# A change to a kernel

A Trainium2 kernel in Tile for eight cores. Each change is traced through the code before it is run; then its result is given, and at the end why.

## The inputs

From the reference program:

~~~python
D_MODEL = 2048
BATCH = 1
SEQ = 256
DEPTH = 1
CTX_LEN = 256
GRID_W = 64
HEAD_DIM = 64
N_Q_HEADS = D_MODEL // (2 * HEAD_DIM)
N_KV_HEADS = N_Q_HEADS // 4
ATTN_WIDTH = N_Q_HEADS * HEAD_DIM
KV_WIDTH = N_KV_HEADS * HEAD_DIM
POOL_WINDOWS = (2, 4, 8, 16)
POOL_GROUPS = len(POOL_WINDOWS)
POOL_WIDTH = D_MODEL - ATTN_WIDTH
POOL_GROUP_DIM = POOL_WIDTH // POOL_GROUPS
MIX_WIDTH = ATTN_WIDTH + POOL_WIDTH
IN_WIDTH = ATTN_WIDTH + 2 * KV_WIDTH + POOL_WIDTH
D_FF = 4 * D_MODEL
WINDOW = 128
BLOCK = 128
ROPE_BASE = 10000.0
N_MOD = 6
EPS = 1e-6
NEG_INF = -1e30
kernel_name = "hymba_style_window_gqa_pool_diffusion_block"
_drawn_inputs = setup_float32
def setup_float32(seed: int = 0) -> dict:
    key = jax.random.key(0)
    ks = jax.random.split(key, 18)
    f32 = jnp.float32
    nrm = lambda k, shape, s: jax.random.normal(k, shape, f32) * s
    return {
        "x": nrm(ks[0], (BATCH, SEQ, D_MODEL), 1.0),
        "c": nrm(ks[1], (BATCH, D_MODEL), 1.0),
        "ctx": nrm(ks[2], (BATCH, CTX_LEN, D_MODEL), 1.0),
        "c_ctx": nrm(ks[3], (D_MODEL,), 1.0),
        "norm_attn_w": 1.0 + nrm(ks[4], (DEPTH, D_MODEL), 0.02),
        "norm_mlp_w": 1.0 + nrm(ks[5], (DEPTH, D_MODEL), 0.02),
        "w_ada": nrm(ks[6], (DEPTH, D_MODEL, N_MOD * D_MODEL), 0.5 * D_MODEL ** -0.5),
        "b_ada": nrm(ks[7], (DEPTH, N_MOD * D_MODEL), 0.02),
        "w_in": nrm(ks[8], (DEPTH, D_MODEL, IN_WIDTH), D_MODEL ** -0.5),
        "attn_sink": nrm(ks[9], (DEPTH, N_Q_HEADS), 1.0),
        "pool_w": nrm(ks[10], (DEPTH, POOL_GROUPS, POOL_GROUP_DIM, POOL_GROUP_DIM), POOL_GROUP_DIM ** -0.5),
        "pool_scale": 1.0 + nrm(ks[11], (DEPTH, POOL_WIDTH), 0.1),
        "w_out": nrm(ks[12], (DEPTH, MIX_WIDTH, D_MODEL), MIX_WIDTH ** -0.5),
        "w_mlp_up": nrm(ks[13], (DEPTH, D_MODEL, D_FF), D_MODEL ** -0.5),
        "w_mlp_down": nrm(ks[14], (DEPTH, D_FF, D_MODEL), D_FF ** -0.5),
        "final_norm_w": 1.0 + nrm(ks[15], (D_MODEL,), 0.02),
    }
def setup_float32(seed=0):
    import zlib
    import numpy as np
    out = dict(_drawn_inputs(seed))
    spreads = {}
    factors = {'ctx': 3.62,
     'norm_attn_w': 8.0,
     'norm_mlp_w': 5.816,
     'attn_sink': 8.0,
     'pool_scale': 2.756,
     'final_norm_w': 2.762}
    for name, (base, spread) in spreads.items():
        noise = np.random.default_rng([zlib.crc32(name.encode()), seed]).standard_normal(out[name].shape)
        drawn = base * np.exp(spread * noise) if base else spread * noise
        out[name] = __import__('jax').numpy.asarray(drawn.astype(out[name].dtype))
    for name, factor in factors.items():
        out[name] = (out[name] * factor).astype(out[name].dtype)
    return out
def setup_inputs():
    return {k: jnp.asarray(v).astype(jnp.bfloat16) for k, v in setup_float32(0).items()}
~~~

## The kernel

This version passes the check below.

~~~python
import numpy as np
import ml_dtypes
import concourse.bass as bass
from concourse import mybir
BF = mybir.dt.bfloat16
H16 = mybir.dt.float16
F32 = mybir.dt.float32
ALU = mybir.AluOpType
ACTF = mybir.ActivationFunctionType
AX = mybir.AxisListType
ALL8 = ("core_a", "core_b", "hbm")
PAIR = ("core_a", "core_b")
EPS = 1e-6
def input_shard_spec():
    return {
        "x": (None, None, ALL8),
        "ctx": (None, None, ALL8),
        "norm_attn_w": (None, ALL8),
        "norm_mlp_w": (None, ALL8),
        "w_in": (None, ALL8, None),
        "attn_sink": (None, ALL8),
        "pool_w": (None, PAIR, None, None),
        "pool_scale": (None, PAIR),
        "w_out": (None, None, ALL8),
        "w_mlp_up": (None, None, ALL8),
        "w_mlp_down": (None, ALL8, None),
    }
def _tables():
    bf = ml_dtypes.bfloat16
    ident = np.eye(128, dtype=np.float32)
    rot = np.zeros((128, 128), np.float32)
    for m in range(128):
        d = m % 32
        if d < 16:
            rot[m + 16, m] = -1.0
        else:
            rot[m - 16, m] = 1.0
    q = np.arange(128)
    mask0 = np.where(q[None, :] > q[:, None], -1e30, 0.0).astype(np.float32)
    mask1 = np.where(q[None, :] < q[:, None], -1e30, 0.0).astype(np.float32)
    tb = np.concatenate([ident, mask0, mask1], axis=1).astype(bf)
    t = np.arange(256)
    inv = 10000.0 ** (-np.arange(0, 32, 2, dtype=np.float32) / np.float32(32))
    inv = inv.astype(np.float32)
    ang = np.zeros((128, 256), np.float32)
    for p in range(128):
        d = p % 64
        pos = (t // 64) if d < 32 else (t % 64)
        ang[p] = pos.astype(np.float32) * inv[d % 16]
    dup = np.zeros((128, 128), np.float32)
    for m in range(128):
        dup[m % 64, m] = 1.0
    t16 = np.concatenate([ident, rot, dup, np.cos(ang), np.sin(ang)], axis=1).astype(np.float16)
    pm = np.zeros((8, 128, 256), np.float32)
    for r in range(8):
        g, h = r // 2, r % 2
        w = (2, 4, 8, 16)[g]
        lo = np.clip(t - w // 2, 0, 256)
        hi = np.clip(t - w // 2 + w, 0, 256)
        s = np.arange(256)[:, None]
        P = ((s >= lo[None]) & (s < hi[None])) / (hi - lo)[None].astype(np.float64)
        P = P - np.eye(256)
        pm[r, :, 0:128] = P[h * 128 : h * 128 + 128, h * 128 : h * 128 + 128]
        halo = P[120:136, h * 128 : h * 128 + 128].copy()
        tok = np.arange(120, 136)
        halo[(tok // 128) == h] = 0
        pm[r, :, 128:256] = np.tile(halo, (8, 1))
    tl = np.zeros((128, 392), np.float32)
    for p in range(128):
        tl[p, 7 + (p % 16) * 8] = 1.0
        tl[p, 136 + (p % 16) * 8 + p // 16] = 1.0
    for j in range(8):
        tl[j, 264 + j : 392 : 8] = 1.0
    ms = np.zeros((128, 128), np.float32)
    for k in range(128):
        ms[k, (k // 8) * 8 : (k // 8) * 8 + 8] = 1.0
    return tb, t16, pm.astype(np.float16), tl.astype(bf), ms
def kernel(tc, ins, outs):
    nc = tc.nc
    tb_np, t16_np, pm_np, tl_np, ms_np = _tables()
    tb_d = nc.inline_tensor(tb_np, name="t_tb")
    t16_d = nc.inline_tensor(t16_np, name="t_t16")
    pm_d = nc.inline_tensor(pm_np, name="t_pm")
    tl_d = nc.inline_tensor(tl_np, name="t_tl")
    ms_d = nc.inline_tensor(ms_np, name="t_ms")
    sync, act, dve, pe = nc.sync, nc.scalar, nc.vector, nc.tensor
    wada = ins["w_ada"][0].rearrange("(p k) (g c) -> p k g c", p=128, g=6)
    SH_A, SC_A, G_A, SH_M, SC_M, G_M = range(6)
    SYNC = mybir.DependencyInfo(mybir.DependencyClass.Sync, mybir.DependencyReason.DATA)
    loads = []
    def ld(out, in_, gate=None, depth=3, track=True):
        i = sync.dma_start(out=out, in_=in_)
        if depth and len(loads) >= depth:
            tc.add_manual_dep(i.ins, loads[-depth].ins.name, SYNC, reason="pace")
        if gate is not None:
            tc.add_manual_dep(i.ins, gate.ins.name, SYNC, reason="gate")
        if track:
            loads.append(i)
        return i
    with tc.sbuf_pool(name="main", bufs=1) as mp, tc.psum_pool(name="ps", bufs=8) as pp, tc.manual_schedule():
        def ps(name, dt=F32):
            return pp.tile([128, 512 if dt == F32 else 1024], dt, tag="ps", name=name)
        tb = mp.tile([128, 384], BF, name="tb")
        t16 = mp.tile([128, 896], H16, name="t16")
        pm = mp.tile([128, 256], H16, name="pm")
        pw = mp.tile([128, 2, 256], BF, name="pw")
        cc_raw = mp.tile([128, 2, 16], BF, name="cc_raw")
        vrow = mp.tile([1, 2306], BF, name="vrow")
        ones = mp.tile([128, 128], BF, name="ones")
        ident = tb[:, 0:128]
        ident16, rotT, dup16 = t16[:, 0:128], t16[:, 128:256], t16[0:64, 256:384]
        cosT, sinT = t16[:, 384:640], t16[:, 640:896]
        wout = mp.tile([128, 16, 256], BF, name="wout")
        wup = [mp.tile([128, 16, 256], BF, name=f"wup{i}") for i in range(4)]
        aT = [mp.tile([128, 8, 128], BF, name=f"aT{h}") for h in range(2)]
        mT = mp.tile([128, 8, 2, 128], BF, name="mT")
        zall = [mp.tile([128, 8, 2, 128], BF, name="zall0"), mp.tile([128, 8, 2, 130], BF, name="zall1")]
        ssall = [mp.tile([8, 128], F32, name=f"ssall{h}") for h in range(2)]
        e0d = mp.tile([128, 8, 4], F32, name="e0d")
        x1r = mp.tile([128, 2, 256], BF, name="x1r")
        gmb = mp.tile([128, 8, 256], BF, name="gmb")
        r4 = [[mp.tile([128, 512], BF, name=f"r4_{h}_{n}") for n in range(4)] for h in range(2)]
        fin = [mp.tile([128, 8, 256], BF, name=f"fin{h}") for h in range(2)]
        xT = mp.tile([128, 2, 256], BF, name="xT")
        mod = mp.tile([128, 6, 2, 2], F32, name="mod")
        vcol = mp.tile([128, 8], F32, name="vcol")
        sC = mp.tile([128, 16, 2], BF, name="sC")
        early = tc.sbuf_pool(name="early", bufs=1)
        ep = early.__enter__()
        xc = ep.tile([128, 4, 256], BF, name="xc")
        win_kv = ep.tile([128, 2, 512], BF, name="win_kv")
        win_q = ep.tile([128, 2, 1024], BF, name="win_q")
        win_u = ep.tile([128, 2, 1024], BF, name="win_u")
        sk = ep.tile([64, 4, 2, 512], H16, name="sk")
        sq = ep.tile([128, 8, 256], H16, name="sq")
        sv = ep.tile([128, 4, 2, 4, 64], H16, name="sv")
        su = ep.tile([128, 4, 2, 256], H16, name="su")
        suh = ep.tile([16, 4, 2, 256], H16, name="suh")
        rk = ep.tile([64, 8, 512], H16, name="rk")
        rq = ep.tile([128, 8, 256], H16, name="rq")
        rv = ep.tile([128, 8, 256], H16, name="rv")
        ru = ep.tile([128, 8, 256], H16, name="ru")
        rb = ep.tile([128, 8, 5], F32, name="rb")
        ruh = ep.tile([128, 256], H16, name="ruh")
        ld(xc[:, 0:2, :], ins["x"][0].rearrange("(t p) f -> p t f", p=128), depth=0)
        pid = sync.partition_id()
        act.dma_start(out=xc[:, 2:4, :], in_=ins["ctx"][0].rearrange("(t p) f -> p t f", p=128))
        wt = mp.tile([128, 512], BF, name="wt")
        epst = mp.tile([128, 1], F32, name="epst")
        dve.memset(epst[:], EPS)
        dve.memset(wt[:], 0.0)
        dve.memset(ones[:], 1.0)
        onef = mp.tile([1, 1], F32, name="onef")
        dve.memset(onef[:], 1.0)
        dmy = mp.tile([128, 4], F32, name="dmy")
        act.activation(dmy[:, 3:4], epst[:], ACTF.Exp)
        act.dma_start(out=cc_raw[:, 0, :], in_=ins["c"][0].rearrange("(p k) -> p k", p=128))
        act.dma_start(out=cc_raw[:, 1, :], in_=ins["c_ctx"].rearrange("(p k) -> p k", p=128))
        act.dma_start(out=tb[:], in_=tb_d[:, :])
        winv = ins["w_in"][0].rearrange("(k p) c -> p k c", p=128)
        ada = {}
        def load_ada(kind, gate=None, depth=3, halves=(0, 1)):
            for hf in halves:
                t = mp.tile([128, 8, 256], BF, tag="ada", bufs=6, name=f"ada{kind}_{hf}")
                ld(t[:], wada[:, hf * 8 : hf * 8 + 8, kind, bass.ds(pid * 256, 256)], gate=gate, depth=depth)
                ada[kind, hf] = t
        def warm(n, name):
            pw_ = ps(f"warm_{name}")
            for _ in range(n):
                pe.matmul(pw_[:], lhsT=wt[:, 0:128], rhs=wt[:], start=True, stop=True)
        G = [list(range(8))]
        shared = [e0d, rk, rq, rv, ru, ruh, rb, mT, x1r, gmb] + aT + zall + ssall + r4[0] + r4[1] + fin
        coll = tc.collective(replica_groups=G, shared_outs=[t[:] for t in shared], sems=30)
        cl = coll.__enter__()
        semi = iter(cl.sems)
        def send(dst, src, pat, rep=True, **kw):
            s = next(semi)
            k = dict(repeat=pat) if rep else dict(rearrange=pat)
            inc = cl.remote_dma_broadcast_einops(dst, src, remote_sem=s, **k, **kw)
            cl.wait_inc(s, inc, acquire=[dst])
        ss = mp.tile([128, 4], F32, name="ss")
        junk = mp.tile([128, 256], BF, name="junk")
        junkd = mp.tile([128, 256], F32, name="junkd")
        ec = mp.tile([128, 32], F32, name="ec")
        for t in range(2):
            dve.scalar_tensor_tensor(junkd[:], xc[:, t, :], 1.0, xc[:, t, :], ALU.mult, ALU.mult, accum_out=ss[:, t : t + 1])
        for t in range(2, 4):
            ss_last = act.activation(junk[:], xc[:, t, :], ACTF.Square, accum_out=ss[:, t : t + 1])
        send(e0d[:], ss[:], "R p f -> S p R f")
        act.activation(ec[:], cc_raw[:].rearrange("p a k -> p (a k)"), ACTF.Exp, scale=-1.0)
        act.activation(dmy[:, 0:1], ec[:, 0:1], ACTF.Sqrt)
        ec1 = mp.tile([128, 32], F32, name="ec1")
        dve.tensor_scalar(ec1[:], ec[:], 1.0, None, ALU.add)
        dve.reciprocal(ec1[:], ec1[:])
        dve.tensor_tensor(
            sC[:].rearrange("p k a -> p a k"), cc_raw[:], ec1[:].rearrange("p (a k) -> p a k", a=2), ALU.mult
        )
        id16 = mp.tile([128, 128], H16, name="id16")
        dve.tensor_copy(id16[:], ident)
        load_ada(SC_A, depth=0)
        ld(vrow[0:1, 1536:1792], ins["norm_attn_w"][0:1, :], depth=0, gate=ss_last)
        ld(
            vrow[0:1, 0:1536].rearrange("o (g c) -> o g c", g=6),
            ins["b_ada"].rearrange("o (g c) -> o g c", g=6)[:, :, bass.ds(pid * 256, 256)],
            depth=0,
        )
        ld(win_kv[:], winv[:, :, 1024:1536], depth=0)
        ld(win_q[:], winv[:, :, 0:1024], depth=0)
        load_ada(SH_A, depth=0, halves=(0,))
        load_ada(SH_A, depth=0, halves=(1,))
        ld(vrow[0:1, 1792:2048], ins["norm_mlp_w"][0:1, :], depth=0)
        ld(vrow[0:1, 2048:2304], ins["pool_scale"][0:1, :], depth=0)
        ld(vrow[0:1, 2304:2306], ins["attn_sink"][0:1, :], depth=0)
        ld(win_u[:], winv[:, :, 1536:2560], depth=0)
        ld(t16[:], t16_d[:, :], depth=0)
        pv = ps("pv")
        def to_col(a, b):
            for i in range(a, min(b, 6)):
                pe.matmul(pv[:, i : i + 1], lhsT=vrow[0:1, 1536 + i * 128 : 1664 + i * 128], rhs=ones[0:1, 0:1], start=True, stop=True)
            if b == 8:
                pe.matmul(pv[:, 6:8], lhsT=ones[0:1, :], rhs=vrow[0:1, 2304:2306], start=True, stop=True)
            dve.tensor_copy(vcol[:, a : min(b, 6)], pv[:, a : min(b, 6)])
            if b == 8:
                dve.tensor_scalar(vcol[:, 6:8], pv[:, 6:8], -1.0, None, ALU.mult)
        pmods = {}
        def ada_mm(kind, hfs=(0, 1)):
            if 0 in hfs:
                pmods[kind] = [ps(f"pmod{kind}_{ft}") for ft in range(2)]
            for hf in hfs:
                for ft in range(2):
                    for k in range(8):
                        pe.matmul(pmods[kind][ft][:, 0:2], lhsT=ada[kind, hf][:, k, ft * 128 : ft * 128 + 128], rhs=sC[:, hf * 8 + k, 0:2], start=(hf == 0 and k == 0), stop=False)
                    if hf:
                        pe.matmul(pmods[kind][ft][:, 0:2], lhsT=vrow[0:1, kind * 256 + ft * 128 : kind * 256 + ft * 128 + 128], rhs=ones[0:1, 0:2], start=False, stop=True)
        def ada_row(kind, k0=0, k1=16):
            if k0 == 0:
                pmods[kind] = ps(f"pmod{kind}")
                pe.matmul(pmods[kind][0:1, 0:256], lhsT=ones[0:1, 0:1], rhs=vrow[0:1, kind * 256 : kind * 256 + 256], start=True, stop=False)
            for k in range(k0, k1):
                pe.matmul(pmods[kind][0:1, 0:256], lhsT=sC[:, k, 0:1], rhs=ada[kind, k // 8][:, k % 8, :], start=False, stop=(k == 15))
            if k1 == 16:
                row = mp.tile([1, 256], F32, tag="mrow", bufs=1, name=f"mrow{kind}")
                dve.tensor_copy(row[:], pmods[kind][0:1, 0:256])
                pmods[kind] = row
        def ada_col(kind, ft):
            if ft == 0:
                pmods[kind] = ps(f"pmod{kind}")
            o = pmods[kind][:, ft : ft + 1]
            for k in range(16):
                pe.matmul(o, lhsT=ada[kind, k // 8][:, k % 8, ft * 128 : ft * 128 + 128], rhs=sC[:, k, 0:1], start=(k == 0), stop=False)
            pe.matmul(o, lhsT=vrow[0:1, kind * 256 + ft * 128 : kind * 256 + ft * 128 + 128], rhs=ones[0:1, 0:1], start=False, stop=True)
        def col_evac(kind):
            dve.tensor_copy(mod[:, kind, :, 0], pmods[kind][:, 0:2])
        def row_to_col(kind):
            row = pmods[kind]
            pc = ps(f"pcol{kind}")
            for ft in range(2):
                pe.matmul(pc[:, ft : ft + 1], lhsT=row[0:1, ft * 128 : ft * 128 + 128], rhs=onef[0:1, 0:1], start=True, stop=True)
            dve.tensor_copy(mod[:, kind, :, 0], pc[:, 0:2])
        warm(10, "a")
        ada_mm(SC_A, (0,))
        warm(6, "b")
        rs = mp.tile([128, 4], F32, name="rs")
        dve.tensor_reduce(rs[:], e0d[:].rearrange("p r t -> p t r"), AX.X, ALU.add)
        act.activation(rs[:], rs[:], ACTF.Sqrt, bias=epst[:], scale=1.0 / 2048)
        dve.reciprocal(rs[:], rs[:])
        xn = ep.tile([128, 4, 256], H16, name="xn")
        for t in range(4):
            if t % 2:
                act.activation(xn[:, t, :], xc[:, t, :], ACTF.Copy, scale=rs[:, t : t + 1])
            else:
                dve.tensor_scalar(xn[:, t, :], xc[:, t, :], rs[:, t : t + 1], None, ALU.mult)
        to_col(0, 2)
        ada_mm(SC_A, (1,))
        amul = mp.tile([128, 2, 2], F32, name="amul")
        for ft in range(2):
            dve.tensor_scalar(amul[:, ft, :], pmods[SC_A][ft][:, 0:2], 1.0, vcol[:, ft : ft + 1], ALU.add, ALU.mult)
        warm(0, "c")
        xnT = []
        for ft in range(2):
            pt = ps(f"pt{ft}", H16)
            for t in range(4):
                pe.transpose(pt[:, t * 128 : t * 128 + 128], xn[:, t, ft * 128 : ft * 128 + 128], id16[:])
            xnT.append(pt)
        warm(0, "d")
        hT = ep.tile([128, 2, 512], H16, name="hT")
        for c in range(2):
            for ft in range(2):
                sl = slice(c * 256, c * 256 + 256)
                if ft:
                    act.activation(hT[:, ft, sl], xnT[ft][:, sl], ACTF.Copy, scale=amul[:, ft, c : c + 1])
                else:
                    dve.tensor_scalar(hT[:, ft, sl], xnT[ft][:, sl], amul[:, ft, c : c + 1], None, ALU.mult)
        for gp in range(2):
            p = ps(f"pk{gp}")
            for kt in range(2):
                pe.matmul(p[:], lhsT=win_kv[:, kt, gp * 128 : gp * 128 + 128], rhs=hT[:, kt, :], start=(kt == 0), stop=(kt == 1))
            for x in range(2):
                (dve.tensor_copy if gp else act.copy)(sk[:, 2 * gp + x, 0, :], p[64 * x : 64 * x + 64, :])
        for gp in (0, 1):
            (dve if gp else nc.gpsimd).tensor_copy(sk[:, 2 * gp : 2 * gp + 2, 1, :], sk[:, 2 * gp : 2 * gp + 2, 0, :])
        send(rk[:], sk[:].rearrange("p g h f -> p (g h) f"), "R p S f -> S p R f", rep=False)
        for i in range(4):
            p = ps(f"pq{i}")
            for j in range(2):
                for kt in range(2):
                    d = i * 2 + j
                    pe.matmul(p[:, j * 256 : j * 256 + 256], lhsT=win_q[:, kt, d * 128 : d * 128 + 128], rhs=hT[:, kt, 0:256], start=(kt == 0), stop=(kt == 1))
            (dve.tensor_copy if i >= 2 else act.copy)(sq[:, 2 * i : 2 * i + 2, :].rearrange("p a b -> p (a b)"), p[:])
        send(rq[:], sq[:], "R p S f -> S p R f", rep=False)
        sb = ep.tile([128, 8, 5], F32, name="sb")
        dve.memset(sb[:], 0.0)
        sh16 = ep.tile([128, 2, 2], H16, name="sh16")
        ada_mm(SH_A)
        for ft in range(2):
            dve.tensor_copy(sh16[:, ft, :], pmods[SH_A][ft][:, 0:2])
        to_col(2, 8)
        pb = ps("pbias")
        for S in range(8):
            for kt in range(2):
                pe.matmul(pb[:, S : S + 1], lhsT=win_q[:, kt, S * 128 : S * 128 + 128], rhs=sh16[:, kt, 0:1], start=(kt == 0), stop=(kt == 1))
        for g in range(4):
            for kt in range(2):
                pe.matmul(pb[0:64, 8 + g * 2 : 10 + g * 2], lhsT=win_kv[:, kt, g * 64 : g * 64 + 64], rhs=sh16[:, kt, :], start=(kt == 0), stop=(kt == 1))
        for g in range(4):
            for kt in range(2):
                pe.matmul(pb[0:64, 16 + g * 2 : 18 + g * 2], lhsT=win_kv[:, kt, 256 + g * 64 : 320 + g * 64], rhs=sh16[:, kt, :], start=(kt == 0), stop=(kt == 1))
        dve.tensor_copy(sb[:, :, 0], pb[:, 0:8])
        for h in range(2):
            dve.tensor_copy(sb[0:64, h::2, 1:3], pb[0:64, 8:16].rearrange("p (g c) -> p g c", g=4))
            sb_last = dve.tensor_copy(sb[0:64, h::2, 3:5], pb[0:64, 16:24].rearrange("p (g c) -> p g c", g=4))
        send(rb[:], sb[:], "R p S f -> S p R f", rep=False)
        load_ada(G_A, depth=0, halves=(0,), gate=sb_last)
        for i in range(2):
            p = ps(f"pvv{i}")
            for j in range(2):
                tt = i * 2 + j
                for kt in range(2):
                    pe.matmul(p[:, j * 256 : j * 256 + 256], lhsT=hT[:, kt, tt * 128 : tt * 128 + 128], rhs=win_kv[:, kt, 256:512], start=(kt == 0), stop=(kt == 1))
            src = p[:].rearrange("p (t g d) -> p g t d", t=2, g=4)
            (dve.tensor_copy if i else act.copy)(sv[:, :, 0, 2 * i : 2 * i + 2, :], src)
        v_last = dve.tensor_copy(sv[:, :, 1, :, :], sv[:, :, 0, :, :])
        send(rv[:], sv[:].rearrange("p g h t d -> p (g h) (t d)"), "R p S f -> S p R f", rep=False)
        ld(pm[:], pm_d[bass.ds(pid, 1), :, :].rearrange("o p c -> (o p) c"), gate=v_last, depth=0)
        ld(pw[:], ins["pool_w"][0, 0].rearrange("(k p) d -> p k d", p=128), depth=0)
        load_ada(G_A, depth=0, halves=(1,))
        load_ada(SC_M, depth=0, halves=(0,))
        def u_proj(tt, engs):
            for n in range(2):
                p = ps(f"pu{tt}{n}")
                for kt in range(2):
                    pe.matmul(p[:], lhsT=hT[:, kt, tt * 128 : tt * 128 + 128], rhs=win_u[:, kt, n * 512 : n * 512 + 512], start=(kt == 0), stop=(kt == 1))
                i = (dve.tensor_copy if engs[n] else act.copy)(su[:, 2 * n : 2 * n + 2, tt, :], p[:].rearrange("p (g c) -> p g c", g=2))
            return i
        u_proj(0, (0, 1))
        upv = ins["w_mlp_up"][0].rearrange("(k p) c -> p k c", p=128)
        def load_up(i, hf, gate=None):
            ld(wup[i][:, hf * 8 : hf * 8 + 8, :], upv[:, hf * 8 : hf * 8 + 8, i * 256 : i * 256 + 256], gate=gate)
        kf = mp.tile([128, 512], H16, name="kf")
        qf = mp.tile([128, 256], H16, name="qf")
        rp = {}
        bsum = mp.tile([128, 5], F32, name="bsum")
        vb16 = mp.tile([64, 2], H16, name="vb16")
        dve.tensor_reduce(bsum[:], rb[:].rearrange("p r f -> p f r"), AX.X, ALU.add)
        dve.tensor_copy(bsum[64:128, 1:3], bsum[0:64, 1:3])
        dve.tensor_copy(vb16[:], bsum[0:64, 3:5])
        def rope_a(psum_sum, name):
            raw = mp.tile([128, 256], H16, name=f"raw_{name}")
            act.activation(raw[:], psum_sum[:, 0:256], ACTF.Identity, bias=bsum[:, 1:2] if name == "k" else bsum[:, 0:1])
            rp[name] = raw
        def rope_b(name, dst):
            raw = rp[name]
            t1 = mp.tile([128, 256], H16, name=f"t1_{name}")
            t2 = mp.tile([128, 256], H16, name=f"t2_{name}")
            dve.tensor_tensor(t1[:], raw[:], cosT, ALU.mult)
            pr = ps(f"prot_{name}")
            pe.matmul(pr[:, 0:256], lhsT=rotT, rhs=raw[:], start=True, stop=True)
            dve.tensor_tensor(t2[:], pr[:, 0:256], sinT, ALU.mult)
            dve.tensor_tensor(dst, t1[:], t2[:], ALU.add)
        pk = ps("pksum")
        for r in range(8):
            pe.matmul(pk[:], lhsT=dup16, rhs=rk[:, r, :], start=(r == 0), stop=(r == 7))
        rope_a(pk, "k")
        pq = ps("pqsum")
        for r in range(8):
            pe.matmul(pq[:, 0:256], lhsT=ident16, rhs=rq[:, r, :], start=(r == 0), stop=(r == 7))
        rope_a(pq, "q")
        act.activation(kf[:, 256:512], pk[:, 256:512], ACTF.Identity, bias=bsum[:, 2:3])
        rope_b("k", kf[:, 0:256])
        rope_b("q", qf[:])
        for n in range(2):
            p = ps(f"puh{n}")
            for kt in range(2):
                pe.matmul(p[0:16, :], lhsT=hT[:, kt, 120:136], rhs=win_u[:, kt, n * 512 : n * 512 + 512], start=(kt == 0), stop=(kt == 1))
            src = p[0:16, :].rearrange("p (g c) -> p g c", g=2)
            act.copy(suh[:, 2 * n : 2 * n + 2, 0, :], src)
        nc.gpsimd.tensor_copy(suh[:, :, 1, :], suh[:, :, 0, :])
        send(ruh[:], suh[:].rearrange("p g h c -> p (g h) c"), "R p S f -> S (R p) f", rep=False)
        u_last = u_proj(1, (0, 0))
        act.activation(dmy[:, 1:2], rs[:, 0:1], ACTF.Exp)
        send(ru[:], su[:].rearrange("p g h c -> p (g h) c"), "R p S f -> S p R f", rep=False)
        load_ada(SC_M, gate=u_last, halves=(1,))
        wov = ins["w_out"][0].rearrange("(k p) c -> p k c", p=128)
        for hf in (1, 0):
            ld(wout[:, hf * 8 : hf * 8 + 8, :], wov[:, hf * 8 : hf * 8 + 8, :])
        pt = ps("pt_raw", BF)
        for ft in range(2):
            for t in range(2):
                pe.transpose(pt[:, ft * 256 + t * 128 : ft * 256 + t * 128 + 128], xc[:, t, ft * 128 : ft * 128 + 128], ident)
        dve.tensor_copy(xT[:].rearrange("p a b -> p (a b)"), pt[:, 0:512])
        def v_sum():
            p = ps("pvsum")
            for r in range(8):
                pe.matmul(p[:, 0:256], lhsT=ident16, rhs=rv[:, r, :], start=(r == 0), stop=False)
            for t in range(4):
                pe.matmul(p[:, t * 64 : t * 64 + 64], lhsT=vb16[:, t // 2 : t // 2 + 1].to_broadcast([64, 128]), rhs=ident16[0:64, 0:64], start=False, stop=(t == 3))
            return p
        V = mp.tile([128, 4, 64], BF, name="V")
        units = [(tq, hd) for tq in range(2) for hd in range(2)]
        S, P = {}, {}
        sm = mp.tile([128, 4, 4], F32, name="sm")
        for i, (tq, hd) in enumerate(units):
            hs = slice(hd * 64, hd * 64 + 64)
            s = ps(f"s{tq}{hd}")
            pe.matmul(s[:], lhsT=qf[hs, tq * 128 : tq * 128 + 128], rhs=kf[hs, :], start=True, stop=False)
            o = 128 if tq == 0 else 0
            pe.matmul(s[:, o : o + 128], lhsT=ident, rhs=tb[:, 128 + tq * 128 : 256 + tq * 128], start=False, stop=True)
            S[tq, hd] = s
            if i == 2:
                ada_col(G_A, 0)
        pvs = v_sum()
        def sink_w(tq):
            ts = slice(2 * tq, 2 * tq + 2)
            dve.tensor_tensor(sm[:, 3, ts], sm[:, 1, ts], vcol[:, 6:8], ALU.subtract)
            act.activation(sm[:, 3, ts], sm[:, 3, ts], ACTF.Exp)
        def p_sums(tq):
            ts = slice(2 * tq, 2 * tq + 2)
            dve.tensor_tensor(sm[:, 2, ts], sm[:, 2, ts], sm[:, 3, ts], ALU.add)
            dve.reciprocal(sm[:, 2, ts], sm[:, 2, ts])
        for i, (tq, hd) in enumerate(units):
            s = S[tq, hd]
            dve.reduce_max(sm[:, 0, i : i + 1], s[:], AX.X)
            dve.tensor_scalar(sm[:, 1, i : i + 1], sm[:, 0, i : i + 1], -0.125, vcol[:, 6 + hd : 7 + hd], ALU.mult, ALU.min)
            Pt = mp.tile([128, 512], BF, tag="P", bufs=4, name=f"P{tq}{hd}")
            act.activation(Pt[:], s[:], ACTF.Exp, bias=sm[:, 1, i : i + 1], scale=0.125, accum_out=sm[:, 2, i : i + 1])
            P[tq, hd] = Pt
            if i == 2:
                act.copy(V[:], pvs[:, 0:256].rearrange("p (t d) -> p t d", t=4))
            if i % 2:
                sink_w(tq)
        PT = {}
        def p_transpose(i):
            tq, hd = units[i]
            pT = ps(f"pT{tq}{hd}", BF)
            for kt in range(4):
                pe.transpose(pT[:, kt * 128 : kt * 128 + 128], P[tq, hd][:, kt * 128 : kt * 128 + 128], ident)
            PT[i] = mp.tile([128, 4, 128], BF, name=f"PT{i}")
            (act.copy if i == 2 else dve.tensor_copy)(PT[i][:].rearrange("p k q -> p (k q)"), pT[:, 0:512])
        attnT = [mp.tile([128, 128], BF, name=f"attnT{tq}") for tq in range(2)]
        ot = [mp.tile([128, 128], BF, name=f"ot{tq}") for tq in range(2)]
        po = [None, None]
        def pv_mm(tq):
            po[tq] = ps(f"po{tq}")
            for hd in range(2):
                for kt in range(4):
                    pe.matmul(po[tq][:, hd * 64 : hd * 64 + 64], lhsT=PT[2 * tq + hd][:, kt, :], rhs=V[:, kt, :], start=(kt == 0), stop=(kt == 3))
        def pv_norm(tq):
            for hd in range(2):
                sc = sm[:, 2, 2 * tq + hd : 2 * tq + hd + 1]
                hs = slice(hd * 64, hd * 64 + 64)
                if tq:
                    act.activation(ot[tq][:, hs], po[tq][:, hs], ACTF.Copy, scale=sc)
                else:
                    dve.tensor_scalar(ot[tq][:, hs], po[tq][:, hs], sc, None, ALU.mult)
        def pv_out(tq):
            pt = ps(f"pot{tq}", BF)
            pe.transpose(pt[:, 0:128], ot[tq][:], ident)
            at_last = (act.copy if tq else dve.tensor_copy)(attnT[tq][:], pt[:, 0:128])
            send(aT[tq][:], attnT[tq][:], "R p t -> S p R t")
            return at_last
        pooled = mp.tile([128, 2, 128], BF, name="pooled")
        mixed = mp.tile([128, 2, 128], BF, name="mixed")
        pp_ = [ps("ppool0"), ps("ppool1")]
        def pool_mm(halo):
            for ct in range(2):
                p = pp_[ct][:, 0:128]
                if halo:
                    pe.matmul(p, lhsT=ruh[:, ct * 128 : ct * 128 + 128], rhs=pm[:, 128:256], start=False, stop=True)
                else:
                    for r in range(8):
                        pe.matmul(p, lhsT=ru[:, r, ct * 128 : ct * 128 + 128], rhs=pm[:, 0:128], start=(r == 0), stop=False)
        def pool_mix():
            pmx = ps("pmix")
            for dt in range(2):
                for ct in range(2):
                    pe.matmul(pmx[:, dt * 128 : dt * 128 + 128], lhsT=pw[:, ct, dt * 128 : dt * 128 + 128], rhs=pooled[:, ct, :], start=(ct == 0), stop=(ct == 1))
            for dt in range(2):
                act.activation(mixed[:, dt, :], pmx[:, dt * 128 : dt * 128 + 128], ACTF.Copy, scale=vcol[:, 4 + dt : 5 + dt])
        p_transpose(0)
        p_transpose(1)
        pool_mm(False)
        pool_mm(True)
        pv_mm(0)
        for ct in range(2):
            dve.tensor_copy(pooled[:, ct, :], pp_[ct][:, 0:128])
        p_transpose(2)
        p_sums(0)
        pv_norm(0)
        pool_mix()
        send(mT[:], mixed[:], "R p d t -> S p R d t")
        p_transpose(3)
        ada_col(G_A, 1)
        pv_out(0)
        pv_mm(1)
        p_sums(1)
        pv_norm(1)
        ada_col(SC_M, 0)
        warm(2, "e")
        at_last = pv_out(1)
        col_evac(G_A)
        load_up(0, 0, gate=at_last)
        load_up(0, 1)
        act.activation(dmy[:, 2:3], sm[:, 2, 0:1], ACTF.Sqrt)
        early.__exit__(None, None, None)
        late = tc.sbuf_pool(name="late", bufs=1, reuse_waits="tile")
        lp = late.__enter__()
        wdn = [lp.tile([128, 8, 512], BF, name=f"wdn{i}") for i in range(4)]
        s4 = [[lp.tile([128, 512], BF, name=f"s4_{h}_{n}") for n in range(4)] for h in range(2)]
        tl = lp.tile([128, 392], BF, name="tl")
        ms = lp.tile([128, 128], F32, name="ms")
        wf8 = lp.tile([8, 256], BF, name="wf8")
        E8 = tl[0:8, 264:392]
        dnv = ins["w_mlp_down"][0].rearrange("(m p) f -> p m f", p=128)
        def load_dn(n):
            for hf in range(2):
                ld(wdn[n][:, hf * 4 : hf * 4 + 4, :], dnv[:, hf * 4 : hf * 4 + 4, n * 512 : n * 512 + 512])
        mmul = mp.tile([128, 2], F32, name="mmul")
        ada_col(SC_M, 1)
        col_evac(SC_M)
        for f2 in range(2):
            dve.tensor_scalar(mmul[:, f2 : f2 + 1], mod[:, SC_M, f2, 0:1], 1.0, vcol[:, 2 + f2 : 3 + f2], ALU.add, ALU.mult)
        ones8 = mp.tile([8, 128], F32, name="ones8")
        dve.memset(ones8[:], 1.0)
        sx1 = mp.tile([128, 2, 256], BF, name="sx1")
        x1 = [mp.tile([128, 2, 128], F32, name=f"x1_{h}") for h in range(2)]
        x1b = [mp.tile([128, 2, 128], BF, name=f"x1b_{h}") for h in range(2)]
        sqx = [mp.tile([128, 2, 128], BF, name=f"sqx_{h}") for h in range(2)]
        zs = [mp.tile([128, 2, 128], BF, name=f"zs_{h}") for h in range(2)]
        shs = mp.tile([128, 2, 2], BF, name="shs")
        dve.memset(shs[:], 0.0)
        def ss_send(h):
            pss = ps(f"pss{h}")
            for ft in range(2):
                pe.matmul(pss[0:1, 0:128], lhsT=ones[:, 0:1], rhs=sqx[h][:, ft, :], start=(ft == 0), stop=(ft == 1))
            ssrow = mp.tile([1, 128], F32, name=f"ssrow{h}")
            dve.tensor_copy(ssrow[:], pss[0:1, 0:128])
            send(ssall[h][:], ssrow[:], "R p f -> S (R p) f")
        rstb = [mp.tile([128, 128], F32, name=f"rstb{h}") for h in range(2)]
        def rstd_bcast(h):
            prs = ps(f"prs{h}")
            pe.matmul(prs[:, 0:128], lhsT=ones8[:], rhs=ssall[h][:], start=True, stop=True)
            act.activation(rstb[h][:], prs[:, 0:128], ACTF.Sqrt, bias=epst[:], scale=1.0 / 2048)
            dve.reciprocal(rstb[h][:], rstb[h][:])
        for h in range(2):
            hs = slice(h * 128, h * 128 + 128)
            py = [ps(f"py{h}{ft}") for ft in range(2)]
            for ft in range(2):
                fs = slice(ft * 128, ft * 128 + 128)
                for k in range(8):
                    g, dt = k // 2, k % 2
                    pe.matmul(py[ft][:, 0:128], lhsT=wout[:, 8 + k, fs], rhs=mT[:, 2 * g + h, dt, :], start=(k == 0), stop=False)
                for k in range(8):
                    pe.matmul(py[ft][:, 0:128], lhsT=wout[:, k, fs], rhs=aT[h][:, k, :], start=False, stop=(k == 7))
                dve.scalar_tensor_tensor(x1[h][:, ft, :], py[ft][:, 0:128], mod[:, G_A, ft, 0:1], xT[:, ft, hs], ALU.mult, ALU.add)
                z_last = act.activation(zs[h][:, ft, :], x1[h][:, ft, :], ACTF.Copy, scale=mmul[:, ft : ft + 1])
            send(zall[h][:, :, :, 0:128], zs[h][:], "R p d t -> S p R d t")
            if h == 1:
                load_up(1, 0, gate=z_last)
                load_up(1, 1)
                load_ada(SH_M)
            act.activation(sqx[h][:], x1[h][:], ACTF.Square)
            dve.tensor_copy(x1b[h][:], x1[h][:])
            if h == 1:
                ss_send(0)
        ss_send(1)
        actT = lp.tile([128, 8, 256], BF, name="actT")
        bm = mp.tile([128, 8], F32, name="bm")
        gmb_done = []
        pu = {}
        def up_mm(m, h, nz=None, ks=(0, 16)):
            nz = nz or (129 if h == 1 else 128)
            if ks[0] == 0:
                pu[m, h] = ps(f"pup{m}{h}")
            for k in range(*ks):
                pe.matmul(pu[m, h][:, 0:nz], lhsT=wup[m // 2][:, k, (m % 2) * 128 : (m % 2) * 128 + 128], rhs=zall[h][:, k // 2, k % 2, 0:nz], start=(k == 0), stop=(k == 15))
        uts = {}
        def up_scale(m):
            for h in range(2):
                uts[m, h] = mp.tile([128, 128], F32, tag="ut", bufs=8, name=f"ut{m}{h}")
                dve.tensor_tensor(uts[m, h][:], pu[m, h][:, 0:128], rstb[h][:], ALU.mult)
        def up_act(m):
            for h in range(2):
                r = mp.tile([128, 128], F32, tag="ur", bufs=2, name=f"ur{m}{h}")
                act.activation(r[:], uts[m, h][:], ACTF.Relu, bias=bm[:, m : m + 1])
                act.activation(actT[:, m, h * 128 : h * 128 + 128], r[:], ACTF.Square)
        def up_evac(m):
            dve.tensor_copy(bm[:, m : m + 1], pu[m, 1][:, 128:129])
            up_scale(m)
            up_act(m)
        def x1_send():
            for h in range(2):
                pt = ps(f"pt_x1{h}", BF)
                for ft in range(2):
                    pe.transpose(pt[:, ft * 128 : ft * 128 + 128], x1b[h][:, ft, :], ident)
                act.copy(sx1[:, h, :], pt[:, 0:256])
            send(x1r[:], sx1[:], "R (S a) h f -> S (R a) h f", rep=False)
        def bias_mm(m):
            pbm = ps(f"pbm{m}")
            for k in range(16):
                pe.matmul(pbm[:, 0:1], lhsT=wup[m // 2][:, k, (m % 2) * 128 : (m % 2) * 128 + 128], rhs=zall[1][:, k // 2, k % 2, 128:129], start=(k == 0), stop=(k == 15))
            dve.tensor_copy(bm[:, m : m + 1], pbm[:, 0:1])
        up_mm(0, 0)
        up_mm(1, 0)
        rstd_bcast(0)
        up_mm(0, 1, 128)
        up_mm(1, 1, 128)
        rstd_bcast(1)
        x1_send()
        for m in (0, 1):
            up_scale(m)
        up_mm(2, 0)
        up_mm(3, 0)
        up_mm(2, 1, 128)
        up_scale(2)
        ada_col(SH_M, 0)
        ada_col(SH_M, 1)
        col_evac(SH_M)
        dve.tensor_copy(shs[:, :, 0:1], mod[:, SH_M, :, 0:1])
        send(zall[1][:, :, :, 128:130], shs[:], "R p d t -> S p R d t")
        up_mm(3, 1, 128)
        up_scale(3)
        for i in range(4, 8):
            load_up(i // 2, i % 2)
        load_ada(G_M)
        load_dn(0)
        ld(tl[:], tl_d[:, :], depth=0, track=False)
        ld(ms[:], ms_d[:, :], depth=0, track=False)
        ld(wf8[:], ins["final_norm_w"].rearrange("(j f) -> j f", j=8), depth=0, track=False)
        for n in range(1, 4):
            load_dn(n)
        for ks in ((0, 8), (8, 16)):
            up_mm(4, 0, ks=ks)
            up_mm(5, 0, ks=ks)
        for m in range(4):
            bias_mm(m)
            up_act(m)
        for m in (4, 5):
            up_mm(m, 1)
            up_evac(m)
        for m in (6, 7):
            up_mm(m, 0)
            up_mm(m, 1)
            up_evac(m)
            if m == 7:
                pg = ps("pg")
                for ft in range(2):
                    pe.matmul(pg[:, ft * 128 : ft * 128 + 128], lhsT=gcol[:, ft : ft + 1].to_broadcast([128, 128]), rhs=ident, start=True, stop=True)
                gms = mp.tile([128, 256], BF, name="gms")
                dve.tensor_copy(gms[:], pg[:, 0:256])
                send(gmb[:], gms[:], "R p f -> S p R f")
            if m == 6:
                ada_col(G_M, 0)
                ada_col(G_M, 1)
                col_evac(G_M)
                gcol = mp.tile([128, 2], BF, name="gcol")
                dve.tensor_copy(gcol[:], mod[:, G_M, :, 0])
        wfr = lp.tile([128, 256], F32, name="wfr")
        def owner_prep():
            p = ps("pwf")
            pe.matmul(p[:, 0:256], lhsT=E8, rhs=wf8[:], start=True, stop=True)
            act.copy(wfr[:], p[:, 0:256])
        fs2 = [mp.tile([128, 2], F32, name=f"fs{h}") for h in range(2)]
        px2 = [None, None]
        xw = [None, None]
        def tail_a(h, ns, first, last):
            if first:
                px2[h] = ps(f"px2{h}")
                pe.matmul(px2[h][:, 0:256], lhsT=tl[:, 136:264], rhs=x1r[:, h, :], start=True, stop=False)
            p = px2[h]
            for j in ns:
                pe.matmul(p[:, 0:256], lhsT=tl[:, 7 - j : 135 - j], rhs=r4[h][j // 2][:, (j % 2) * 256 : (j % 2) * 256 + 256], start=False, stop=(last and j == ns[-1]))
            if last:
                act.activation(junk[:], p[:, 0:256], ACTF.Square, accum_out=fs2[h][:, 0:1])
                xw[h] = lp.tile([128, 256], F32, name=f"xw{h}")
                dve.tensor_tensor(xw[h][:], p[:, 0:256], wfr[:], ALU.mult)
        def tail_b(h, parts=1):
            pf = ps(f"pf{h}")
            pe.matmul(pf[:, 0:1], lhsT=ms[:], rhs=fs2[h][:, 0:1], start=True, stop=True)
            act.activation(fs2[h][:, 1:2], pf[:, 0:1], ACTF.Sqrt, bias=epst[:], scale=1.0 / 2048)
            dve.reciprocal(fs2[h][:, 1:2], fs2[h][:, 1:2])
            fo = mp.tile([128, 256], BF, name=f"fo{h}")
            dve.tensor_scalar(fo[:], xw[h][:], fs2[h][:, 1:2], None, ALU.mult)
            ov = outs[0][0, h * 128 : h * 128 + 128, :].rearrange("(t a) (j f) -> (a j) t f", a=16, j=8)
            w = 128 // parts
            for q in range(parts):
                sl = slice(q * w, q * w + w)
                send(fin[h][sl], fo[sl, :], "R p f -> S p R f")
                (act if q else sync).dma_start(out=ov[sl], in_=fin[h][sl])
        dorder = [(0, 0), (0, 1), (1, 0), (2, 0), (3, 0), (1, 1), (2, 1), (3, 1)]
        for i, (n, h) in enumerate(dorder):
            parts = 2 if i == 7 else 1
            w = 512 // parts
            for q in range(parts):
                cs_ = slice(q * w, q * w + w)
                p = ps(f"pd{n}{h}{q}")
                for m in range(8):
                    pe.matmul(p[:, 0:w], lhsT=actT[:, m, h * 128 : h * 128 + 128], rhs=wdn[n][:, m, cs_], start=(m == 0), stop=(m == 7))
                    if i == 6 and m == 1:
                        tail_a(0, list(range(8)), True, True)
                    if i == 6 and m == 5:
                        tail_b(0)
                gv = gmb[:].rearrange("p a b -> p (a b)")[:, n * 512 + q * w : n * 512 + q * w + w]
                dve.tensor_tensor(s4[h][n][:, cs_], p[:, 0:w], gv, ALU.mult)
                send(r4[h][n][:, cs_], s4[h][n][:, cs_], "R (S a) f -> S (R a) f", rep=False)
            if i == 3:
                owner_prep()
        tail_a(1, list(range(6)), True, False)
        tail_a(1, [6, 7], False, True)
        tail_b(1, 2)
        coll.__exit__(None, None, None)
        late.__exit__(None, None, None)
~~~

## The check

Each version is built for the chip and then run in the instruction-level simulator with its race detector on. The run must end, and the outputs must be finite and agree with the reference within bounds. A version can fail by a data race, a semaphore race, a deadlock, NaN or inf, wrong values, a read of memory that it has not written, or a refusal by the build. The simulator fills memory that was never written with NaN and refuses most reads of bytes that still belong to an earlier tile. Tile gives a tile its slot at its first write; tiles of one tag take their slots in the order in which the code first writes them, while other ready work may be reordered; a deadlock over slots is found when the kernel is built.

## Change 1, to the kernel above

~~~diff
--- before.py
+++ after.py
@@ -28,13 +28,6 @@
 def _tables():
     bf = ml_dtypes.bfloat16
     ident = np.eye(128, dtype=np.float32)
-    rot = np.zeros((128, 128), np.float32)
-    for m in range(128):
-        d = m % 32
-        if d < 16:
-            rot[m + 16, m] = -1.0
-        else:
-            rot[m - 16, m] = 1.0
     q = np.arange(128)
     mask0 = np.where(q[None, :] > q[:, None], -1e30, 0.0).astype(np.float32)
     mask1 = np.where(q[None, :] < q[:, None], -1e30, 0.0).astype(np.float32)
@@ -47,10 +40,7 @@
         d = p % 64
         pos = (t // 64) if d < 32 else (t % 64)
         ang[p] = pos.astype(np.float32) * inv[d % 16]
-    dup = np.zeros((128, 128), np.float32)
-    for m in range(128):
-        dup[m % 64, m] = 1.0
-    t16 = np.concatenate([ident, rot, dup, np.cos(ang), np.sin(ang)], axis=1).astype(np.float16)
+    t16 = np.concatenate([np.cos(ang), np.sin(ang)], axis=1).astype(np.float16)
     pm = np.zeros((8, 128, 256), np.float32)
     for r in range(8):
         g, h = r // 2, r % 2
@@ -101,15 +91,17 @@
         def ps(name, dt=F32):
             return pp.tile([128, 512 if dt == F32 else 1024], dt, tag="ps", name=name)
         tb = mp.tile([128, 384], BF, name="tb")
-        t16 = mp.tile([128, 896], H16, name="t16")
+        t16 = mp.tile([128, 512], H16, name="t16")
         pm = mp.tile([128, 256], H16, name="pm")
         pw = mp.tile([128, 2, 256], BF, name="pw")
         cc_raw = mp.tile([128, 2, 16], BF, name="cc_raw")
         vrow = mp.tile([1, 2306], BF, name="vrow")
         ones = mp.tile([128, 128], BF, name="ones")
         ident = tb[:, 0:128]
-        ident16, rotT, dup16 = t16[:, 0:128], t16[:, 128:256], t16[0:64, 256:384]
-        cosT, sinT = t16[:, 384:640], t16[:, 640:896]
+        cosT, sinT = t16[:, 0:256], t16[:, 256:512]
+        id16 = mp.tile([128, 128], H16, name="id16")
+        rot16 = mp.tile([128, 128], H16, name="rot16")
+        dup16 = mp.tile([64, 128], H16, name="dup16")
         wout = mp.tile([128, 16, 256], BF, name="wout")
         wup = [mp.tile([128, 16, 256], BF, name=f"wup{i}") for i in range(4)]
         aT = [mp.tile([128, 8, 128], BF, name=f"aT{h}") for h in range(2)]
@@ -142,9 +134,11 @@
         ru = ep.tile([128, 8, 256], H16, name="ru")
         rb = ep.tile([128, 8, 5], F32, name="rb")
         ruh = ep.tile([128, 256], H16, name="ruh")
-        ld(xc[:, 0:2, :], ins["x"][0].rearrange("(t p) f -> p t f", p=128), depth=0)
         pid = sync.partition_id()
+        act.dma_start(out=xc[:, 0:2, :], in_=ins["x"][0].rearrange("(t p) f -> p t f", p=128))
         act.dma_start(out=xc[:, 2:4, :], in_=ins["ctx"][0].rearrange("(t p) f -> p t f", p=128))
+        act.dma_start(out=cc_raw[:, 0, :], in_=ins["c"][0].rearrange("(p k) -> p k", p=128))
+        act.dma_start(out=cc_raw[:, 1, :], in_=ins["c_ctx"].rearrange("(p k) -> p k", p=128))
         wt = mp.tile([128, 512], BF, name="wt")
         epst = mp.tile([128, 1], F32, name="epst")
         dve.memset(epst[:], EPS)
@@ -154,9 +148,6 @@
         dve.memset(onef[:], 1.0)
         dmy = mp.tile([128, 4], F32, name="dmy")
         act.activation(dmy[:, 3:4], epst[:], ACTF.Exp)
-        act.dma_start(out=cc_raw[:, 0, :], in_=ins["c"][0].rearrange("(p k) -> p k", p=128))
-        act.dma_start(out=cc_raw[:, 1, :], in_=ins["c_ctx"].rearrange("(p k) -> p k", p=128))
-        act.dma_start(out=tb[:], in_=tb_d[:, :])
         winv = ins["w_in"][0].rearrange("(k p) c -> p k c", p=128)
         ada = {}
         def load_ada(kind, gate=None, depth=3, halves=(0, 1)):
@@ -168,6 +159,8 @@
             pw_ = ps(f"warm_{name}")
             for _ in range(n):
                 pe.matmul(pw_[:], lhsT=wt[:, 0:128], rhs=wt[:], start=True, stop=True)
+        load_ada(SC_A, depth=0)
+        ld(tb[:], tb_d[:, :], depth=0)
         G = [list(range(8))]
         shared = [e0d, rk, rq, rv, ru, ruh, rb, mT, x1r, gmb] + aT + zall + ssall + r4[0] + r4[1] + fin
         coll = tc.collective(replica_groups=G, shared_outs=[t[:] for t in shared], sems=30)
@@ -195,9 +188,13 @@
         dve.tensor_tensor(
             sC[:].rearrange("p k a -> p a k"), cc_raw[:], ec1[:].rearrange("p (a k) -> p a k", a=2), ALU.mult
         )
-        id16 = mp.tile([128, 128], H16, name="id16")
         dve.tensor_copy(id16[:], ident)
-        load_ada(SC_A, depth=0)
+        for x in range(2):
+            dve.tensor_copy(dup16[:, 64 * x : 64 * x + 64], ident[0:64, 0:64])
+        rv4 = rot16[:].rearrange("p (b x d) -> p b x d", b=4, x=2)
+        iv4 = ident.rearrange("p (b x d) -> p b x d", b=4, x=2)
+        dve.tensor_scalar(rv4[:, :, 0, :], iv4[:, :, 1, :], -1.0, None, ALU.mult)
+        dve.tensor_copy(rv4[:, :, 1, :], iv4[:, :, 0, :])
         ld(vrow[0:1, 1536:1792], ins["norm_attn_w"][0:1, :], depth=0, gate=ss_last)
         ld(
             vrow[0:1, 0:1536].rearrange("o (g c) -> o g c", g=6),
@@ -211,7 +208,6 @@
         ld(vrow[0:1, 1792:2048], ins["norm_mlp_w"][0:1, :], depth=0)
         ld(vrow[0:1, 2048:2304], ins["pool_scale"][0:1, :], depth=0)
         ld(vrow[0:1, 2304:2306], ins["attn_sink"][0:1, :], depth=0)
-        ld(win_u[:], winv[:, :, 1536:2560], depth=0)
         ld(t16[:], t16_d[:, :], depth=0)
         pv = ps("pv")
         def to_col(a, b):
@@ -298,8 +294,9 @@
             for x in range(2):
                 (dve.tensor_copy if gp else act.copy)(sk[:, 2 * gp + x, 0, :], p[64 * x : 64 * x + 64, :])
         for gp in (0, 1):
-            (dve if gp else nc.gpsimd).tensor_copy(sk[:, 2 * gp : 2 * gp + 2, 1, :], sk[:, 2 * gp : 2 * gp + 2, 0, :])
+            k_last = (dve if gp else nc.gpsimd).tensor_copy(sk[:, 2 * gp : 2 * gp + 2, 1, :], sk[:, 2 * gp : 2 * gp + 2, 0, :])
         send(rk[:], sk[:].rearrange("p g h f -> p (g h) f"), "R p S f -> S p R f", rep=False)
+        ld(win_u[:], winv[:, :, 1536:2560], depth=0, gate=k_last)
         for i in range(4):
             p = ps(f"pq{i}")
             for j in range(2):
@@ -308,6 +305,16 @@
                     pe.matmul(p[:, j * 256 : j * 256 + 256], lhsT=win_q[:, kt, d * 128 : d * 128 + 128], rhs=hT[:, kt, 0:256], start=(kt == 0), stop=(kt == 1))
             (dve.tensor_copy if i >= 2 else act.copy)(sq[:, 2 * i : 2 * i + 2, :].rearrange("p a b -> p (a b)"), p[:])
         send(rq[:], sq[:], "R p S f -> S p R f", rep=False)
+        for i in range(2):
+            p = ps(f"pvv{i}")
+            for j in range(2):
+                tt = i * 2 + j
+                for kt in range(2):
+                    pe.matmul(p[:, j * 256 : j * 256 + 256], lhsT=hT[:, kt, tt * 128 : tt * 128 + 128], rhs=win_kv[:, kt, 256:512], start=(kt == 0), stop=(kt == 1))
+            src = p[:].rearrange("p (t g d) -> p g t d", t=2, g=4)
+            (dve.tensor_copy if i else act.copy)(sv[:, :, 0, 2 * i : 2 * i + 2, :], src)
+        v_last = dve.tensor_copy(sv[:, :, 1, :, :], sv[:, :, 0, :, :])
+        act.activation(dmy[:, 1:2], rs[:, 0:1], ACTF.Exp)
         sb = ep.tile([128, 8, 5], F32, name="sb")
         dve.memset(sb[:], 0.0)
         sh16 = ep.tile([128, 2, 2], H16, name="sh16")
@@ -330,17 +337,8 @@
             dve.tensor_copy(sb[0:64, h::2, 1:3], pb[0:64, 8:16].rearrange("p (g c) -> p g c", g=4))
             sb_last = dve.tensor_copy(sb[0:64, h::2, 3:5], pb[0:64, 16:24].rearrange("p (g c) -> p g c", g=4))
         send(rb[:], sb[:], "R p S f -> S p R f", rep=False)
+        send(rv[:], sv[:].rearrange("p g h t d -> p (g h) (t d)"), "R p S f -> S p R f", rep=False)
         load_ada(G_A, depth=0, halves=(0,), gate=sb_last)
-        for i in range(2):
-            p = ps(f"pvv{i}")
-            for j in range(2):
-                tt = i * 2 + j
-                for kt in range(2):
-                    pe.matmul(p[:, j * 256 : j * 256 + 256], lhsT=hT[:, kt, tt * 128 : tt * 128 + 128], rhs=win_kv[:, kt, 256:512], start=(kt == 0), stop=(kt == 1))
-            src = p[:].rearrange("p (t g d) -> p g t d", t=2, g=4)
-            (dve.tensor_copy if i else act.copy)(sv[:, :, 0, 2 * i : 2 * i + 2, :], src)
-        v_last = dve.tensor_copy(sv[:, :, 1, :, :], sv[:, :, 0, :, :])
-        send(rv[:], sv[:].rearrange("p g h t d -> p (g h) (t d)"), "R p S f -> S p R f", rep=False)
         ld(pm[:], pm_d[bass.ds(pid, 1), :, :].rearrange("o p c -> (o p) c"), gate=v_last, depth=0)
         ld(pw[:], ins["pool_w"][0, 0].rearrange("(k p) d -> p k d", p=128), depth=0)
         load_ada(G_A, depth=0, halves=(1,))
@@ -352,7 +350,6 @@
                     pe.matmul(p[:], lhsT=hT[:, kt, tt * 128 : tt * 128 + 128], rhs=win_u[:, kt, n * 512 : n * 512 + 512], start=(kt == 0), stop=(kt == 1))
                 i = (dve.tensor_copy if engs[n] else act.copy)(su[:, 2 * n : 2 * n + 2, tt, :], p[:].rearrange("p (g c) -> p g c", g=2))
             return i
-        u_proj(0, (0, 1))
         upv = ins["w_mlp_up"][0].rearrange("(k p) c -> p k c", p=128)
         def load_up(i, hf, gate=None):
             ld(wup[i][:, hf * 8 : hf * 8 + 8, :], upv[:, hf * 8 : hf * 8 + 8, i * 256 : i * 256 + 256], gate=gate)
@@ -374,16 +371,16 @@
             t2 = mp.tile([128, 256], H16, name=f"t2_{name}")
             dve.tensor_tensor(t1[:], raw[:], cosT, ALU.mult)
             pr = ps(f"prot_{name}")
-            pe.matmul(pr[:, 0:256], lhsT=rotT, rhs=raw[:], start=True, stop=True)
+            pe.matmul(pr[:, 0:256], lhsT=rot16[:], rhs=raw[:], start=True, stop=True)
             dve.tensor_tensor(t2[:], pr[:, 0:256], sinT, ALU.mult)
             dve.tensor_tensor(dst, t1[:], t2[:], ALU.add)
         pk = ps("pksum")
         for r in range(8):
-            pe.matmul(pk[:], lhsT=dup16, rhs=rk[:, r, :], start=(r == 0), stop=(r == 7))
+            pe.matmul(pk[:], lhsT=dup16[:], rhs=rk[:, r, :], start=(r == 0), stop=(r == 7))
         rope_a(pk, "k")
         pq = ps("pqsum")
         for r in range(8):
-            pe.matmul(pq[:, 0:256], lhsT=ident16, rhs=rq[:, r, :], start=(r == 0), stop=(r == 7))
+            pe.matmul(pq[:, 0:256], lhsT=id16[:], rhs=rq[:, r, :], start=(r == 0), stop=(r == 7))
         rope_a(pq, "q")
         act.activation(kf[:, 256:512], pk[:, 256:512], ACTF.Identity, bias=bsum[:, 2:3])
         rope_b("k", kf[:, 0:256])
@@ -396,8 +393,8 @@
             act.copy(suh[:, 2 * n : 2 * n + 2, 0, :], src)
         nc.gpsimd.tensor_copy(suh[:, :, 1, :], suh[:, :, 0, :])
         send(ruh[:], suh[:].rearrange("p g h c -> p (g h) c"), "R p S f -> S (R p) f", rep=False)
-        u_last = u_proj(1, (0, 0))
-        act.activation(dmy[:, 1:2], rs[:, 0:1], ACTF.Exp)
+        u_proj(0, (0, 1))
+        u_last = u_proj(1, (0, 1))
         send(ru[:], su[:].rearrange("p g h c -> p (g h) c"), "R p S f -> S p R f", rep=False)
         load_ada(SC_M, gate=u_last, halves=(1,))
         wov = ins["w_out"][0].rearrange("(k p) c -> p k c", p=128)
@@ -411,9 +408,9 @@
         def v_sum():
             p = ps("pvsum")
             for r in range(8):
-                pe.matmul(p[:, 0:256], lhsT=ident16, rhs=rv[:, r, :], start=(r == 0), stop=False)
+                pe.matmul(p[:, 0:256], lhsT=id16[:], rhs=rv[:, r, :], start=(r == 0), stop=False)
             for t in range(4):
-                pe.matmul(p[:, t * 64 : t * 64 + 64], lhsT=vb16[:, t // 2 : t // 2 + 1].to_broadcast([64, 128]), rhs=ident16[0:64, 0:64], start=False, stop=(t == 3))
+                pe.matmul(p[:, t * 64 : t * 64 + 64], lhsT=vb16[:, t // 2 : t // 2 + 1].to_broadcast([64, 128]), rhs=id16[0:64, 0:64], start=False, stop=(t == 3))
             return p
         V = mp.tile([128, 4, 64], BF, name="V")
         units = [(tq, hd) for tq in range(2) for hd in range(2)]
~~~

### Trace

1. Inventory, in diff order.
- `_tables`: `rot` and `dup` go; `t16` shrinks to cos and sin, 512 columns.
- Tiles: `t16` becomes [128, 512]; `id16` is declared earlier; `rot16` [128, 128] and `dup16` [64, 128] are new.
- Start loads: x moves from sync to act; the two `cc_raw` loads move up; `tb` moves from act to sync behind `load_ada(SC_A)`, both before the collective opens.
- Vector engine: five short ops now build `id16`, `dup16` and `rot16` from `ident`.
- `win_u` load: moved after `send(rk...)`, gated on `k_last`.
- v projection (`pvv0`, `pvv1`, `sv`, `v_last`) and the `dmy[:, 1:2]` Exp move before `sb`; `send(rv...)` now follows `send(rb...)` directly.
- `u_proj(0)` moves after the `ruh` send; `u_proj(1)` uses engines (0, 1).
- `ident16`, `rotT`, `dup16` uses are renamed.

2. Does `rot16` equal the old table? Old: for m % 32 < 16, `rot[m + 16, m] = -1.0`; otherwise `rot[m - 16, m] = 1.0`. The view `"p (b x d) -> p b x d", b=4, x=2` gives d = 16 and column 32b + 16x + d. For b=0, x=0, d=0, column 0 takes -1 times ident column 16, so -1 is at row 16. For b=2, x=0, d=5, column 69 takes column 85, so -1 is at row 85 = 69 + 16. For b=3, x=1, d=15, column 127 takes column 111, so +1 is at row 111 = 127 - 16. All agree. The two writes cover x=0 and x=1, hence all 128 columns, and no NaN byte stays. The other entries of the first half are -0.0, which adds nothing.

3. Does `dup16` match? Old rows 0 to 63 had a one at [m % 64, m]. The loop writes columns 0:64 and 64:128 from `ident[0:64, 0:64]`, so column 70 has its one at row 6. As lhsT it is [64, 128] against `rk[:, r, :]` of [64, 512]: contraction 64 on both. Values 0, 1 and -1 are exact in bf16 and fp16. The new ops are SBUF to SBUF on the vector engine with one tensor input each, so no pair of SBUF inputs in different quadrants arises.

4. Who writes `ident` before those reads? `ld(tb[:], tb_d[:, :], depth=0)` now stands before the `tensor_copy` ops, so the read has a traced writer. A different issuing queue does not matter, since the dependency is on the tile and Tile emits the semaphore wait. `t16` is [128, 512] and its inline table concatenates two [128, 256] arrays; `cosT` is 0:256 and `sinT` 256:512. The load precedes both rope calls.

5. Does any old name survive? `ident16` had uses in `pqsum` and twice in `v_sum`, all replaced by `id16`; `id16[0:64, 0:64]` has contraction 64 against `vb16` [64, ...]. `rotT` had one use, replaced. `rv4` and `iv4` do not shadow the tile `rv`. The loop name `x` shadows no tile. `k_last` ends as the gp=1 vector instruction and exists before its use as a gate.

6. Could the SC_A load before the collective lack something? It needs `pid`, which `sync.partition_id()` sets earlier, and `load_ada`, whose definition precedes it. The old call is removed, so there is no double load. Tag `ada` has six slots; first writes are still SC_A 0, 1, SH_A 0, 1, G_A 0, 1, then SC_M 0. The seventh takes a slot freed once `ada_mm(SC_A, ...)` has read it, well before. The order is unchanged.

7. Can the gated `win_u` block the sync queue into a cycle? Loads before it are `vrow`, `win_kv`, `win_q`, SH_A and `t16`. `k_last` needs `sk`, hence `hT`, `amul`, SC_A, `vrow` norm weights, `win_kv` and the `e0d` exchange; all those loads precede it on the queue. The exchange needs x and ctx, issued on act with no gate. Behind `win_u` come G_A (gate `sb_last`), `pm` (gate `v_last`), `pw`, G_A half 1 and SC_M. `sb_last` needs SH_A, `vrow` and `win_q`, none behind it. `win_u` is first read by `puh`, later in the code. No cycle.

8. Pacing: `loads` loses the x entry and reorders a few, but `loads[-depth]` always names an earlier load. `u_last` is now the vector copy of n=1 instead of an act copy. Does the ru send still wait for the act copy of n=0? It reads all of `su`, so tile tracking covers both writers; `u_last` only gates a load.

9. PSUM slots: tag `ps` has eight. The long holder is `pv`, from `to_col(0, 2)` to `to_col(2, 8)`. New order of first writes after `pv`: pt0, pt1, pk0, pk1, pq0..3, pvv0, pvv1, two SH_A tiles, `pbias`. A strict ring would put pq3 on the slot of `pv`, eight tiles earlier, yet that sequence was already there and builds, so freed slots must be taken as they come. At `pbias` the tiles with reads still ahead in program order are `pv` (only until `to_col(2, 8)`, just before) and the SH_A pair, already copied. The pvv tiles are read before SH_A is written. At ropes: `pk`, `pq`, `prot_*`, `puh*`, then four `pu` tiles, each with its copy directly behind. The count of tiles with reads still ahead stays well under eight.

10. Moved v projection: `hT` and `win_kv` are ready, as for k. `v_last` reads `sv[:, :, 0]` after the act copy for i=0 and the vector copy for i=1, both complete writers of their halves. `send(rv...)` stands after both halves of `sv` are written. Send order remains rk, rq, rb, rv, ruh, ru, so `semi` hands out the same semaphores. The moved Exp reads `rs`, written long before, and writes a scratch column.

11. Moved `u_proj(0)`: it writes `su[:, :, 0, :]`, `u_proj(1)` writes `su[:, :, 1, :]`, both before `send(ru...)`. `win_u` and `hT` stay live in the early pool until its exit, later than all of these.

12. Space: `t16` loses 768 bytes per partition, `rot16` and `dup16` add 256 each, for a net fall of 256.

13. Weighing: no step leaves a fault. The riskiest new access is the matmul on `rot16`, whose bytes come from two strided writes; `dve.tensor_copy(rv4[:, :, 1, :], iv4[:, :, 0, :])` completes its coverage. The gated `win_u` load is next, closed by its consumers all standing later. The forecast is a pass.

Verdict before the run: it passes the check (chance of passing: 90 in 100).

### Result

The version passed the check.

## Why change 1 passed

A near version read memory that it had not written, or went out of bounds:

~~~text
concourse.bass_interp.WorkerFailure: Worker process crashed during simulation: 1 (exit code 1), 2 (exit code 1), 3 (exit code 1), 4 (exit code 1), 5 (exit code 1), 6 (exit code 1), 7 (exit code 1), 8 (exit code 1)
Worker 1 raised RuntimeError: Attempt to read data for sbuf tensor tb_102 (id: 6) accessed memory that's uninitialized
(The other workers' errors are in this exception's `raised`, and on stderr.)
~~~

From that version to this one:

~~~diff
--- before.py
+++ after.py
@@ -160,4 +160,6 @@
             for _ in range(n):
                 pe.matmul(pw_[:], lhsT=wt[:, 0:128], rhs=wt[:], start=True, stop=True)
+        load_ada(SC_A, depth=0)
+        ld(tb[:], tb_d[:, :], depth=0)
         G = [list(range(8))]
         shared = [e0d, rk, rq, rv, ru, ruh, rb, mT, x1r, gmb] + aT + zall + ssall + r4[0] + r4[1] + fin
@@ -194,6 +196,4 @@
         dve.tensor_scalar(rv4[:, :, 0, :], iv4[:, :, 1, :], -1.0, None, ALU.mult)
         dve.tensor_copy(rv4[:, :, 1, :], iv4[:, :, 0, :])
-        load_ada(SC_A, depth=0)
-        ld(tb[:], tb_d[:, :], depth=0)
         ld(vrow[0:1, 1536:1792], ins["norm_attn_w"][0:1, :], depth=0, gate=ss_last)
         ld(
~~~

The riskiest spot is the three constants now computed on chip from `ident`, that is `tb[:, 0:128]`. `dve.tensor_copy(id16[:], ident)`, the two `dup16` copies and the two `rv4` writes all read `tb`. What keeps them right is `ld(tb[:], tb_d[:, :], depth=0)`, which here stands before `coll = tc.collective(...)` and so before all five reads in code order.

The near version had that load after `dve.tensor_copy(rv4[:, :, 1, :], iv4[:, :, 0, :])`. Its message names `tb_102` as uninitialized. Tile derives a wait from accesses traced earlier; a read traced before its only writer gets none on it. The likely reader is the first one, `dve.tensor_copy(id16[:], ident)`; the message names no instruction. In the kernel before the change, `act.dma_start(out=tb[:], in_=tb_d[:, :])` stood ahead of that copy and protected it. The change removes that line, so the new `ld` must take its place.

The deciding rule, write traced before read, comes from the language's dependency tracking together with the message. The contents also hold: `rot16` has -1 at row m+16 and +1 at row m-16, and its two writes cover all 128 columns.

The trace in hindsight. The forecast was right, and step 4 decides it: the moved `tb` load precedes the copies. Step 13 ranks `rot16` coverage as riskiest, while the near version broke on `tb`, but step 4 had already closed that.

Step 9 is false in "the tiles with reads still ahead in program order are `pv` (only until `to_col(2, 8)`, just before)": after `to_col(2, 8)` `pv` has none, and the SH_A pair, already copied, has none either. Its list of first writes after `pv` is complete: `warm_a`, the two SC_A tiles and `warm_b` are first written before `pv`, and the empty warms are never written. Its "freed slots must be taken as they come" is an inference about the allocator from the earlier build; the pass settles that the slots suffice. Step 12 recounts: 768 less 512 is 256 bytes. Step 7's list of loads before `win_u` leaves out SC_A and `tb`, which also precede it on the queue, and step 8 does not say that `loads` gains the `tb` entry; neither changes the verdict. The pass also settles the `win_u` gate doubt.

To carry over. When a change derives constants on chip from a loaded table and moves that load, check that the load stands in the code before the first derived read, since Tile orders a read only behind writes already traced.
